# A change to a kernel

A Trainium2 kernel in raw Bass. Each change is traced through the code before it is run; then its result is given, and at the end why.

## The inputs

From the reference program:

~~~python
D_MODEL = 1024
BATCH = 1
SEQ = 1024
DEPTH = 2
DEC_BATCH = 8
DEC_SEQ = 8
PAST_LEN = 1024
PAGE_SIZE = 128
N_MIXERS = 2
N_A = (DEPTH + 1) // 2
N_B = DEPTH // 2
RW_HEAD = 64
RW_HEADS = D_MODEL // RW_HEAD
RW_DECAY_LORA = 64
RW_AAA_LORA = 64
RW_GATE_LORA = 160
RW_GN_EPS = 64e-5
ATT_GROUPS = ((128, 1), (512, 4), (2048, 16))
N_GROUPS = 3
ATT_HEADS = 8
ATT_HEAD_DIM = 64
ATT_WIDTH = ATT_HEADS * ATT_HEAD_DIM
ATT_SCALE = ATT_HEAD_DIM ** -0.5
ROT_DIM = ATT_HEAD_DIM // 4
ROPE_THETA = 500000.0
D_FF = 2816
CONV_W = 3
NORM_EPS = 1e-6
F32 = jnp.float32
kernel_name = 'hybrid_rwkv7_dilated_swa_convffn_step'
_drawn_inputs = setup_inputs
def setup_inputs(seed: int = 0) -> dict:
    key = jax.random.key(seed)
    ks = iter(jax.random.split(key, 64))
    nrm = lambda shape, scale=1.0: jax.random.normal(next(ks), shape, F32) * scale
    D = D_MODEL
    H, N = RW_HEADS, RW_HEAD
    F2 = 2 * D_FF
    wl = [min(w, PAST_LEN) for (w, _) in ATT_GROUPS]
    kvshape = lambda L: (N_B, DEC_BATCH, L, 2, ATT_HEADS, ATT_HEAD_DIM)
    return {
        'x_prompt': nrm((BATCH, SEQ, D)),
        'x_sample': nrm((DEC_BATCH, DEC_SEQ, D)),
        'state_shift': nrm((N_A, DEC_BATCH, D)),
        'state_wkv': nrm((N_A, DEC_BATCH, H, N, N), 0.3),
        'cache_kv_w128': nrm(kvshape(wl[0])),
        'cache_kv_w512': nrm(kvshape(wl[1])),
        'cache_kv_w2048': nrm(kvshape(wl[2])),
        'state_conv': nrm((DEPTH, DEC_BATCH, CONV_W - 1, F2)),
        'norm_g': 1.0 + nrm((DEPTH, 4, D), 0.05),
        'rw_mu': jax.random.uniform(next(ks), (N_A, 6, D), F32),
        'rw_wr': nrm((N_A, D, D), D ** -0.5),
        'rw_wk': nrm((N_A, D, D), D ** -0.5),
        'rw_wv': nrm((N_A, D, D), D ** -0.5),
        'rw_wo': nrm((N_A, D, D), D ** -0.5),
        'rw_w0': nrm((N_A, D), 0.5),
        'rw_w1': nrm((N_A, D, RW_DECAY_LORA), D ** -0.5),
        'rw_w2': nrm((N_A, RW_DECAY_LORA, D), 0.3 * RW_DECAY_LORA ** -0.5),
        'rw_a0': nrm((N_A, D), 0.5),
        'rw_a1': nrm((N_A, D, RW_AAA_LORA), D ** -0.5),
        'rw_a2': nrm((N_A, RW_AAA_LORA, D), 0.3 * RW_AAA_LORA ** -0.5),
        'rw_g1': nrm((N_A, D, RW_GATE_LORA), D ** -0.5),
        'rw_g2': nrm((N_A, RW_GATE_LORA, D), RW_GATE_LORA ** -0.5),
        'rw_kk': 0.85 + nrm((N_A, D), 0.05),
        'rw_ka': 1.0 + nrm((N_A, D), 0.05),
        'rw_rk': nrm((N_A, H, N), 0.1),
        'rw_lnx_g': 1.0 + nrm((N_A, D), 0.05),
        'rw_lnx_b': nrm((N_A, D), 0.02),
        'at_wqkv': nrm((N_B, D, 3 * N_GROUPS * ATT_WIDTH), D ** -0.5),
        'at_wo': nrm((N_B, ATT_WIDTH, D), ATT_WIDTH ** -0.5),
        'ff_wup': nrm((DEPTH, D, F2), D ** -0.5),
        'ff_conv_w': nrm((DEPTH, CONV_W, F2), CONV_W ** -0.5),
        'ff_conv_b': nrm((DEPTH, F2), 0.02),
        'ff_wdown': nrm((DEPTH, D_FF, D), D_FF ** -0.5),
    }
def setup_inputs(seed=0):
    import zlib
    import numpy as np
    out = dict(_drawn_inputs(seed))
    spreads = {}
    factors = {}
    for name, (base, spread) in spreads.items():
        noise = np.random.default_rng([zlib.crc32(name.encode()), seed]).standard_normal(out[name].shape)
        drawn = base * np.exp(spread * noise) if base else spread * noise
        out[name] = __import__('jax').numpy.asarray(drawn.astype(out[name].dtype))
    for name, factor in factors.items():
        out[name] = (out[name] * factor).astype(out[name].dtype)
    return out
~~~

## The kernel

This version passes the check below. Parts that the changes do not touch are left out, as marked.

~~~python
from contextlib import ExitStack
import numpy as np
import concourse.bass as bass
from concourse import mybir
F32 = mybir.dt.float32
ACT = mybir.ActivationFunctionType
ALU = mybir.AluOpType
AX = mybir.AxisListType
D, SEQ, NB, NS = 1024, 1024, 8, 8
P = 128
KT = D // P
T = SEQ + NB * NS
DFF = 2816
FT = DFF // P
PAIRS, HD, C = D // 128, 64, 64
NCH = T // C
GROUPS3 = ((128, 1), (512, 4), (2048, 16))
AP_ = 4
# ... lines 19 to 22 left out
TB = [(0, 384), (384, 384), (768, 320)]
class Machine:
    def __init__(self, nc, ctx):
# ... lines 26 to 31 left out
        self.tmp = sb("tmp", 5216)
        self.ng = sb("gains", 2 * 4 * KT)
        self.ident = sb("ident", P)
        self.ones = sb("ones", P)
        self.eps = sb("eps", 2)
        self.small = sb("small", 24)
        self.ps = ctx.enter_context(nc.psum_tensor("ps", [P, 8, 512], F32))
        self.norm_sems = [ctx.enter_context(nc.semaphore(f"norm_{n}")) for n in (
# ... lines 40 to 63 left out
    squared, summed, rooted, inverted, scaled = m.norm_sems
# ... lines 65 to 98 left out
def tail(m, a, layer, src, kt, weights, mixed, reload=None):
# ... lines 100 to 109 left out
    at = {u: n + 1 for n, u in enumerate(ups)}
    with ExitStack() as ctx:
        sem = lambda n: ctx.enter_context(nc.semaphore(f"t{layer}_{n}"))
# ... lines 113 to 115 left out
        vin = [sem(f"vec{s}") for s in range(2)]
# ... lines 117 to 123 left out
        stat, rooted, inverted, spread, applied = (sem(n) for n in ("stat", "rooted", "inverted", "spread", "applied"))
# ... lines 125 to 139 left out
        SQ, ACC, TMP = zip(buffers(m.big, 17 * T), buffers(m.tmp, 0))
# ... lines 141 to 356 left out
        def _(dve):
# ... lines 358 to 412 left out
            for f in range(FT):
# ... lines 414 to 418 left out
                for q, dst in enumerate((gate, cval)):
# ... lines 420 to 429 left out
                    for j in (1, 2):
                        for out, tap in parts:
                            dve.drain()
                            ins = dve.scalar_tensor_tensor(out=out, in0=tap(j), scalar=cw(j), in1=out, op0=ALU.mult, op1=ALU.add)
# ... lines 434 to 452 left out
def rwkv_inputs(m, a, scratch):
# ... lines 454 to 457 left out
    with ExitStack() as ctx:
        sem = lambda n: ctx.enter_context(nc.semaphore(f"in_{n}"))
# ... lines 460 to 465 left out
        lora = tiles(m.big, 16 * T, 3, T)
# ... lines 467 to 470 left out
        prev = tiles(m.tmp, KT * L1 + 48, KT, NB)
# ... lines 472 to 500 left out
        def _(dve):
# ... lines 502 to 504 left out
            for k in range(KT):
# ... lines 506 to 508 left out
                ins = dve.tensor_tensor(xs[:, :, 0], prev[:, k, :], hs[:, :, 0], ALU.subtract)
# ... lines 510 to 518 left out
        def _(pe):
            u = 0
            for j, cols in enumerate(((0, 64), (64, 128), (128, 256), (256, 288))):
                src = (0, 1, 0, 0)[j]
                lo = 64 if j == 1 else 0
# ... lines 524 to 548 left out
        def _(act):
            for j, (tile, lo, rows, func) in enumerate(((0, 0, 64, ACT.Tanh), (0, 64, 64, ACT.Copy),
                                                        (1, 0, 128, ACT.Sigmoid), (2, 0, 32, ACT.Sigmoid))):
                for b, (t0, n) in enumerate(TB):
                    act.wait_ge(product, 3 * j + b + 1)
                    act.activation(lora[lo:lo + rows, tile, t0:t0 + n], m.ps[lo:lo + rows, 3 * (j % 2) + b, 0:n],
                                   func).then_inc(copied, 1)
            with act.Fori(0, NU // 2) as i:
                for s in range(2):
                    for b, (t0, n) in enumerate(TB):
                        act.wait_ge(product, i * 6 + (12 + 3 * s + b + 1))
                        act.activation(stage[:, s, t0:t0 + n], m.ps[:, 3 * s + b, 0:n], ACT.Copy).then_inc(copied, 1)
def rwkv_core(m, a, scratch):
    nc = m.nc
    G3 = [(0, 6), (6, 12), (12, NCH)]
# ... lines 564 to 570 stand in the diff
                                                  (i, "x2"), (i, "y2")]
# ... lines 572 to 592 stand in the diff
    def numbered(first, before, after, end):
        order = list(first)
        for i in range(PAIRS):
# ... lines 596 to 598 left out
    SUMS = numbered([(0, "levels"), (0, "keys")], ["vars"], ([], ["keys"], ["W", "U"]), [(LAST, "vars")])
    ACTS = numbered([(0, "squares"), (0, "roots"), (0, "powers")], ["deviations", "deviation_roots"],
                    (["queries"], ["squares", "roots", "powers"], ["U"]), [(LAST, "deviations"), (LAST, "deviation_roots")])
    with ExitStack() as ctx:
        sem = lambda n: ctx.enter_context(nc.semaphore(f"rw_{n}"))
        ld_r = [sem(f"load_r{n}") for n in range(2)]
        consts, zeroed, ld_k, ld_v, ld_w, ld_g, ld_s, out_s = (
            sem(n) for n in ("consts", "zeroed", "load_k", "load_v", "load_lora", "load_gate", "load_state",
                             "state_out"))
        full, outd, outa, yfull, ytaken, am = (
            sem(n) for n in ("psum_full", "dve_out", "act_out", "y_full", "y_out", "level_mask"))
# ... lines 610 to 615 left out
        V, G, Kk, SG, A, LS, EP, EI, B, K = (row(m.big, n) for n in (0, 1, 2, 3, 4, 5, 6, 7, 8, 9))
        YT, SQ = row(m.big, 10), row(m.big, 11)
# ... lines 618 to 622 left out
        lora = tiles(m.big, 16 * T, 3, T)
        um, vm = (SQ[:, n * NB * HD:(n + 1) * NB * HD].rearrange("p (b v) -> p b v", b=NB) for n in range(2))
        offs = {"tmp": 0}
        def small(w):
            o = offs["tmp"]
            offs["tmp"] += w
            assert offs["tmp"] <= 5216
            return m.tmp[:, o:o + w]
# ... lines 631 to 637 left out
        lw = small(2 * P).rearrange("p (n j) -> p n j", n=2)
        lg = small(2 * P).rearrange("p (n j) -> p n j", n=2)
# ... lines 640 to 646 left out
        PW0, PA0, PKK, PKA, PRK, PLG, PLB = range(7)
        col = lambda i, j: pv[:, i, j:j + 1]
        bc = lambda ap, n: ap.unsqueeze(1).broadcast_to([ap.shape[0], n, ap.shape[1]])
        halves = ((0, 64), (64, 128))
        heads = (slice(0, 64), slice(64, 128))
        EVENTS = ("q0", "diff", "rkr", "inv", "ready")
        def prepared(i, event):
            return 5 * i + EVENTS.index(event) + 1
        def bank(i, st, g, c0=0, c1=None):
            n = G3[g][1] - G3[g][0] if c1 is None else c1
# ... lines 657 to 662 stand in the diff
            who, before = TAKEN[i, st]
            eng.wait_ge({"d": outd, "a": outa, "y": ytaken}[who], before + g + 1)
        block = ctx.enter_context(nc.Block())
        @block.sync
        def _(sp):
            def fetch(dst, n, signal):
                sp.dma_start(dst, scratch[n]).then_inc(signal, 16)
            sp.dma_start(lw, a["lw2"][0, :, 0:2, :]).then_inc(ld_w, 16)
            sp.dma_start(pv, a["pv"].rearrange("i p n -> p i n")).then_inc(consts, 16)
            fetch(Kk, PAIRS, ld_k)
# ... lines 673 to 675 left out
            for lo, hi in halves:
                sp.dma_start(lm[lo:hi], a["c_level"][lo:hi, :, lo:hi]).then_inc(consts, 16)
            fetch(Rt[0], 0, ld_r[0])
# ... lines 679 to 685 stand in the diff
                    sp.wait_ge(prep_d, prepared(i, "ready"))
                    fetch(Kk, PAIRS + i + 1, ld_k)
                    if i:
# ... lines 689 to 695 stand in the diff
                sp.dma_start(lg, a["lw2"][i, :, 2:4, :]).then_inc(ld_g, 16)
                if i:
                    sp.wait_ge(std, (i - 1) * 17 + 17)
                    sp.dma_start(a["o_state"][i - 1], sout).then_inc(out_s, 16)
                    sp.dma_start(sbc, a["s0c"][i]).then_inc(ld_s, 16)
                if i < LAST:
                    wait_full(sp, i, "vt", 2)
                    fetch(V, 2 * PAIRS + i + 1, ld_v)
            sp.wait_ge(std, LAST * 17 + 17)
            sp.dma_start(a["o_state"][LAST], sout).then_inc(out_s, 16)
            sp.wait_ge(out_s, 16 * PAIRS)
        @block.gpsimd
        def _(pool):
            pool.memset(qm, 0.0).then_inc(zeroed, 1)
            pool.wait_ge(consts, 9 * 16)
            for i in range(PAIRS):
                for g, (c0, c1) in enumerate(G3):
                    wait_taken(pool, i, "at", g)
                    pool.tensor_tensor(AMc[:, c0:c1, :], ATc[:, c0:c1, :], bc(lm[:, 0, :], c1 - c0), ALU.mult).then_inc(am, 1)
                pool.wait_ge(acts, ACTS[i, "U"])
                pool.tensor_tensor(um, bc(Us, NB), rowb.unsqueeze(2).broadcast_to([P, NB, HD]), ALU.mult)
                pool.tensor_tensor(vm, bc(VTc[:, SC, :], NB), rowb.unsqueeze(2).broadcast_to([P, NB, HD]),
# ... lines 718 to 728 stand in the diff
            def roots(j):
                act.wait_ge(small_ps, SUMS[j, "keys"])
                act.activation(rootk, m.ps[:, 6, 0:18], ACT.Sqrt).then_inc(acts, 1)
            def powers(j):
                act.wait_ge(prep_d, prepared(j, "diff"))
                act.activation(EP, LS, ACT.Exp, scale=-DEC)
                act.activation(SG, SG, ACT.Exp, scale=-DEC)
            def inverse_powers(j):
                wait_full(act, j, "bonus", 2)
                act.activation(EI, LS, ACT.Exp, scale=DEC)
                act.drain()
                act.activation(pend[j % 2][:, 0:PC], EP[:, C - 1:SEQ:C], ACT.Copy)
                act.activation(pend[j % 2][:, PC:PC + NB], EP[:, SEQ + NS - 1:T:NS], ACT.Copy).then_inc(acts, 1)
            def out(i, st, dst, scale=1.0):
                for g, (c0, c1) in enumerate(G3):
                    wait_full(act, i, st, g)
                    act.activation(dst[:, c0:c1, :], bank(i, st, g), ACT.Copy, scale=scale).then_inc(outa, 1)
            def take_y(i, g):
                t0, n = TB[g]
                act.wait_ge(yfull, 3 * i + g + 1)
                act.activation(YT[:, t0:t0 + n], flat(i, "Y", g), ACT.Copy).then_inc(ytaken, 1)
            def deviations(i):
                wait_taken(act, i, "mean", 2)
                act.activation(SQ, YT, ACT.Square).then_inc(acts, 1)
            def deviation_roots(i):
# ... lines 754 to 772 stand in the diff
                if i:
                    deviations(i - 1)
                out(i, "bt", BTc)
                if i:
                    deviation_roots(i - 1)
                out(i, "kt", KTc)
                out(i, "vt", VTc)
                act.wait_ge(prep_d, prepared(i, "ready"))
                dst = qm.rearrange("p (b x) -> p b x", x=C + NS)[:, :, 0:NS]
                act.activation(dst, Qt[i % 2][:, SEQ:T].rearrange("p (b s) -> p b s", b=NB), ACT.Copy).then_inc(acts, 1)
# ... lines 783 to 785 left out
                out(i, "bv", BVc)
# ... lines 787 to 792 left out
                out(i, "G", Gc, scale=-1.0)
                act.wait_ge(small_ps, SUMS[i, "U"])
# ... lines 795 to 810 stand in the diff
        @block.vector
        def _(dve):
            def normal_key(j):
# ... lines 814 to 825 stand in the diff
            def bonus_terms(j):
                dve.wait_ge(ld_r[j % 2], 16 * (j // 2 + 1))
                dve.drain()
                dve.scalar_tensor_tensor(out=EI, in0=Rt[j % 2], scalar=col(j, PRK), in1=Kk, op0=ALU.mult,
                                         op1=ALU.mult).then_inc(prep_d, 1)
            def inverse_norms(j):
                dve.wait_ge(acts, ACTS[j, "roots"])
                dve.tensor_scalar(invk, rootk, 1e-12, None, ALU.max)
                dve.drain()
                dve.reciprocal(invk, invk).then_inc(prep_d, 1)
            def unit_keys(j):
                for g, (t0, n) in enumerate(TB):
                    wait_full(dve, j, "kn", g)
                    dve.tensor_tensor(Qt[j % 2][:, t0:t0 + n], Qt[j % 2][:, t0:t0 + n], flat(j, "kn", g), ALU.mult).then_inc(outd, 1)
# ... lines 840 to 843 left out
                    dve.tensor_tensor(BB[j % 2][:, t0:t0 + n], V[:, t0:t0 + n], flat(j, "bonus", g), ALU.mult).then_inc(outd, 1)
# ... lines 845 to 860 left out
            def mask(i, st, which, dst):
                for g, (c0, c1) in enumerate(G3):
                    wait_full(dve, i, st, g)
                    for s0, s1, sampled in split(g):
                        ins = dve.tensor_tensor(dst[:, s0:s1, :], bank(i, st, g, s0 - c0, s1 - c0),
# ... lines 866 to 913 left out
            for i in range(PAIRS):
# ... lines 915 to 936 left out
                    dve.tensor_tensor(Xc[:, c0:c1, :], bc(two, c1 - c0), bank(i, "t0", g), ALU.subtract).then_inc(outd, 1)
# ... lines 938 to 982 left out
                for g, (c0, c1) in enumerate(G3):
# ... lines 984 to 986 left out
                    dve.tensor_tensor(r, r, bank(i, "RP", g, 0, c1 - c0), ALU.subtract).then_inc(outd, 1)
# ... lines 988 to 991 left out
                for c in range(1, PC):
                    dve.wait_ge(stp, i * 16 + c)
                    dst = Sc[:, c, :] if c < PC - 1 else sout[:, 8, :]
                    dve.scalar_tensor_tensor(out=dst, in0=m.ps[:, 6 + c % 2, 0:HD], scalar=pend[i % 2][:, c:c + 1],
                                             in1=Nc[:, c, :], op0=ALU.mult, op1=ALU.add).then_inc(std, 1)
# ... lines 997 to 999 left out
            finish(LAST)
        @block.tensor
# ... lines 1002 to 1022 stand in the diff
                    mm = pe.matmul(m.ps[:, bank_, 2 * j:2 * j + 2], src[:, t0:t0 + P], bones[:, 0:P:64], start=True, stop=True)
                mm.then_inc(small_ps, 1)
            def spread(i, st, inv):
                for g in range(3):
                    free(i, st, g)
                    for j in range(3 * g, 3 * g + 3):
                        rows = slice(0, P) if j < 8 else slice(64, P)
                        for h, r in enumerate(heads):
                            mm = pe.matmul(m.ps[r, 3 * SLOT[i, st] + g, (j - 3 * g) * P:(j - 3 * g) * P + (P if j < 8 else 64)],
                                           inv[rows, 2 * j + h:2 * j + h + 1].broadcast_to([P if j < 8 else 64, 64]),
                                           m.ident[rows, rows], start=True, stop=True)
                    mm.then_inc(full, 1)
# ... lines 1035 to 1042 left out
            def bonus(j):
# ... lines 1044 to 1056 left out
            def chunks(i, st, parts, before=None, last=NCH):
                for g, (c0, c1) in enumerate(G3):
# ... lines 1059 to 1067 left out
                    mm.then_inc(full, 1)
            def y_part(i, c, lhs, rhs, start, stop, width=(0, C)):
                g = [g for g, (c0, c1) in enumerate(G3) if c0 <= c < c1][0]
                for r in heads:
                    o = (c - G3[g][0]) * C
                    mm = pe.matmul(m.ps[r, 3 * SLOT[i, "Y"] + g, o + width[0]:o + width[1]], lhs[r], rhs[r],
                                   start=start, stop=stop, skip_group_check=True)
                return mm
            pe.wait_ge(consts, 9 * 16)
            for l in range(6):
                for r in heads:
# ... lines 1079 to 1094 stand in the diff
                pe.wait_ge(prep_d, prepared(i, "ready"))
                chunks(i, "at", [(Bc, Qch)])
                chunks(i, "kq", [(Kc, Qch)])
# ... lines 1098 to 1101 left out
                chunks(i, "bt", [(Bc, two)])
# ... lines 1103 to 1109 left out
                chunks(i, "bv", [(KQc, VTc)], lambda g: (wait_taken(pe, i, "vt", g), wait_taken(pe, i, "kq", g)))
# ... lines 1111 to 1155 left out
                for c in range(1, PC):
                    pe.wait_ge(std, i * 17 + c)
                    for r in heads:
                        mm = pe.matmul(m.ps[r, 6 + c % 2, 0:HD], Ec[r, c, :], Sc[r, c - 1, :], start=True, stop=True)
                    mm.then_inc(stp, 1)
                    if c == 1:
                        wait_taken(pe, i, "RP", 2)
# ... lines 1163 to 1174 stand in the diff
                    for r in heads:
                        mm = pe.matmul(m.ps[r, 6, :], lhs[r, SC, :], rhs[r].rearrange("p b v -> p (b v)"), start=(q == 0), stop=(q == 1))
                mm.then_inc(stp, 1)
# ... lines 1178 to 1180 left out
AO_TILE = 13
def prompt_attention(m, a, scratch):
    nc = m.nc
    SLOTS = [(i, g) for i in range(AP_) for g in range(3)]
# ... lines 1185 to 1189 left out
    TAKEN, counts = {}, {"a": 0, "d": 0}
    for s, p in PIECES:
        who = "d" if p[0] in ("rQ", "rK") else "a"
        counts[who] += 1
        TAKEN[s, p] = (who, counts[who])
    with ExitStack() as ctx:
        sem = lambda n: ctx.enter_context(nc.semaphore(f"pa_{n}"))
        consts, proj, pta, ptd, roped, kvst = (
            sem(n) for n in ("consts", "proj", "proj_act", "proj_dve", "roped", "kv_stored"))
        sfull, biased, maxed, expd, ptfull, pt, nfull, ntaken = (
            sem(n) for n in ("scores", "biased", "maxed", "exp", "pt_psum", "pt", "out_psum", "out"))
        diff, wexp = sem("diff"), sem("weight_exp")
        wl = [sem(f"wl{n}") for n in range(3)]
        bt = lambda n: m.big[:, n * T:(n + 1) * T]
        Q, K, V, R, QP, COS, SIN = [bt(0), bt(4)], [bt(1), bt(5)], bt(2), bt(3), bt(6)[:, 0:SEQ], bt(20), bt(21)
        rows = {"Q": Q, "K": K, "V": [V, V]}
        NMZ0 = [tiles(m.big, 7 * T, 3, T), tiles(m.tmp, 0, 3, SEQ)]
        NMZ12 = [tiles(m.big, 10 * T, 3, T), tiles(m.big, 17 * T, 3, T)]
        AO = tiles(m.big, AO_TILE * T, AP_, T)
# ... lines 1209 to 1211 left out
        nm = m.tmp[:, o + 512:o + 528].rearrange("p (i h) -> p i h", i=8)
        zz = m.tmp[:, o + 528:o + 544].rearrange("p (i h) -> p i h", i=8)
        Vt = m.tmp[:, o + 544:o + 544 + 8 * P].rearrange("p (n j) -> p n j", n=8)
        wt = [tiles(m.w, n * D, KT, P) for n in range(3)]
        SM = [m.w[:, 3 * D + s * 1024:3 * D + s * 1024 + 512].rearrange("p (h k) -> p h k", h=2) for s in range(2)]
# ... lines 1217 to 1237 left out
        def wait_taken(eng, s, p):
            who, count = TAKEN[s, p]
            eng.wait_ge(pta if who == "a" else ptd, count)
# ... lines 1241 to 1264 left out
        def _(pe):
# ... lines 1266 to 1283 left out
            def transposes(s, p):
# ... lines 1285 to 1287 left out
                for n in range(4 * p[1], 4 * p[1] + 4):
                    for half, lhs in stationary(V, g, n):
                        dst = m.ps[half, ring(s, p), (n % 4) * P:(n % 4 + 1) * P]
# ... lines 1291 to 1305 left out
            def scores(s, n):
                g = SLOTS[s][1]
                if n == 0:
                    pe.wait_ge(roped, 2 * s + 2)
                if 8 * s + n >= 2:
                    pe.wait_ge(biased, 8 * s + n - 1)
                for q, kt in ((0, before(g, n)), (1, n)):
                    for h in range(2):
                        r = slice(64 * h, 64 * h + 64)
                        if kt is None:
                            continue
                        lhs = tok(Q[s % 2][r], g, n) if g < 2 else QP[r, n * P:(n + 1) * P]
                        mm = pe.matmul(m.ps[:, 2 + 2 * (n % 2) + h, q * P:(q + 1) * P], lhs, tok(K[s % 2][r], g, kt),
                                       start=True, stop=True)
                mm.then_inc(sfull, 1)
            def turn(s, n):
                g = SLOTS[s][1]
                pe.wait_ge(expd, 8 * s + n + 1)
                if 8 * s + n >= 1:
                    pe.wait_ge(pt, 8 * s + n)
                for h in range(2):
                    for q in range(2):
                        if q or before(g, n) is not None:
                            mm = pe.transpose(m.ps[:, 6, (2 * h + q) * P:(2 * h + q + 1) * P],
                                              SM[n % 2][:, h, q * P:(q + 1) * P], m.ident[:, :])
                mm.then_inc(ptfull, 1)
# ... lines 1332 to 1367 left out
        def _(act):
# ... lines 1369 to 1381 left out
            def exps(s, n):
                act.wait_ge(maxed, 8 * s + n + 1)
                lo = 0 if before(SLOTS[s][1], n) is not None else P
                for h in range(2):
                    ins = act.activation(SM[n % 2][:, h, lo:2 * P], SM[n % 2][:, h, lo:2 * P], ACT.Exp,
                                         bias=nm[:, n, h:h + 1], accum_out=zz[:, n, h:h + 1])
                ins.then_inc(expd, 1)
            def take_turned(s, n):
# ... lines 1390 to 1393 left out
                lo = 0 if before(SLOTS[s][1], n) is not None else 1
# ... lines 1395 to 1417 left out
        def _(dve):
            def turned(s, p):
# ... lines 1420 to 1435 left out
            def bias(s, n):
                g = SLOTS[s][1]
                lo, k0 = (0, 0) if before(g, n) is not None else (P, 1)
# ... lines 1439 to 1442 left out
                mk = masks[:, k0:2, :].rearrange("p n k -> p (n k)") if g < 2 else masks[:, 2, :]
# ... lines 1444 to 1448 left out
            def take_values(s, n):
                i, g = SLOTS[s]
                dve.wait_ge(nfull, 8 * s + n + 1)
                src = m.ps[:, 7, 0:3 * P].rearrange("p (c q) -> p c q", c=3)
                if g == 2:
                    src = src.rearrange("p c (r j) -> p c r j", r=2)
# ... lines 1455 to 1486 left out
            for s, (i, g) in enumerate(SLOTS):
                for n in range(10):
# ... lines 1489 to 1492 left out
                    if s + 1 < NSLOT:
                        for p in STEPS[n]:
                            if p[0] in ("rQ", "rK"):
                                turned(s + 1, p)
                    if n >= 2:
                        take_values(s, n - 2)
            for n in range(10):
                merge(AP_ - 1, n)
def sampled_attention(m, a, scratch):
    nc = m.nc
    NK, CW = 9, (320, 512, 512)
# ... lines 1504 to 1514 stand in the diff
        vv = [m.big[:, o:o + w9].rearrange("p (n c) -> p n c", n=NK) for o in (2 * w9, 17 * T)]
# ... lines 1516 to 1635 stand in the diff
    with ExitStack() as ctx:
        m = Machine(nc, ctx)
        load_constants(m, a)
# ... lines 1639 to 1651 left out
def _constants():
# ... lines 1653 to 1685 left out
    turned = (e < 16)[:, None]
# ... lines 1687 to 1693 left out
    for rnd in range(NB // 2):
# ... lines 1695 to 1741 left out
    c0 = np.asarray(inp["cache_kv_w128"])[0]
# ... lines 1743 to 1754 left out
    cw, cb, st = (np.asarray(inp[n]) for n in ("ff_conv_w", "ff_conv_b", "state_conv"))
# ... lines 1756 to 1758 left out
    st = st.reshape(2, NB, 2, 2, FT, P)
# ... lines 1760 to 1778 left out
    st = o["o_state"].reshape(PAIRS, 2, HD, 9, HD).transpose(3, 0, 1, 4, 2).reshape(9, 2 * PAIRS, HD, HD)
# ... lines 1780 to 1787 left out
~~~

## The check

Each version is built for the chip and then run in the instruction-level simulator with its race detector on. The run must end, and the outputs must be finite and agree with the reference within bounds. A version can fail by a data race, a semaphore race, a deadlock, NaN or inf, wrong values, a read of memory that it has not written, or a refusal by the build. The simulator fills memory that was never written with NaN and refuses most reads of bytes that still belong to an earlier tile.

## Change 1, to the kernel above

~~~diff
--- before.py
+++ after.py
@@ -564,7 +564,7 @@
     PC = NCH - 1
     SC = NCH - 1
     LAST = PAIRS - 1
-    PIPE = [(0, "sig"), (0, "a"), (0, "kn"), (0, "bonus"), (1, "sig"), (1, "a")]
+    PIPE = [(0, "sa"), (0, "kn"), (0, "bonus"), (1, "sa")]
     for i in range(PAIRS):
         PIPE += [(i, "at"), (i, "kq")] + ([(i - 1, "mean")] if i else []) + [(i, "rb"), (i, "rk"), (i, "bt"), (i, "kt"), (i, "vt")]
         PIPE += ([(i - 1, "vn")] if i else []) + [(i, "qt"), (i, "bv"), (i, "t0"), (i, "t1"), (i, "x1"), (i, "y1"), (i, "t2"),
@@ -572,21 +572,21 @@
         PIPE += ([(i + 1, "kn")] if i < LAST else []) + [(i, "t3"), (i, "x3"), (i, "y3")]
         PIPE += ([(i + 1, "bonus")] if i < LAST else []) + [(i, "t4"), (i, "x4"), (i, "y4"), (i, "t5"), (i, "y5"), (i, "G"),
                                                             (i, "H"), (i, "E"), (i, "N"), (i, "RP"), (i, "Y")]
-        PIPE += ([(i + 2, "sig"), (i + 2, "a")] if i + 2 < PAIRS else []) + [(i, "g")]
+        PIPE += ([(i + 2, "sa")] if i + 2 < PAIRS else []) + [(i, "g")]
     PIPE += [(LAST, "mean"), (LAST, "vn")]
-    BY_ACT = {"sig", "a", "g", "bt", "kt", "vt", "qt", "bv", "G"}
+    BY_ACT = {"sa", "g", "bt", "kt", "vt", "qt", "bv", "G"}
     SLOT, BEFORE, FULL, TAKEN = {}, {}, {}, {}
     slot, last, counts = 1, {}, {"d": 0, "a": 0, "y": 0, "full": 0}
     for n, (i, st) in enumerate(PIPE):
         prev = PIPE[n - 1][1] if n else None
-        if not (n > 6 and (st == "a" or st == "g" and prev == "a" or st == "at")):
+        if not (st == "g" and prev == "sa" or st == "at"):
             slot = 1 - slot
         SLOT[i, st] = slot
         BEFORE[i, st] = last.get(slot)
         last[slot] = (i, st)
         who = "y" if st == "Y" else "a" if st in BY_ACT else "d"
         TAKEN[i, st] = (who, counts[who])
-        counts[who] += 3
+        counts[who] += 6 if st == "sa" else 3
         if st != "Y":
             FULL[i, st] = counts["full"]
             counts["full"] += 3
@@ -657,6 +657,8 @@
             return m.ps[:, 3 * SLOT[i, st] + g, c0 * C:n * C].rearrange("p (c s) -> p c s", s=C)
         def flat(i, st, g):
             return m.ps[:, 3 * SLOT[i, st] + g, 0:TB[g][1]]
+        def both(i, q):
+            return m.ps[:, 3 * SLOT[i, "sa"] + q % 3, 0:TB[q // 2][1]]
         def wait_full(eng, i, st, g):
             eng.wait_ge(full, FULL[i, st] + g + 1)
         def wait_taken(eng, i, st, g):
@@ -679,7 +681,7 @@
             fetch(V, 2 * PAIRS, ld_v)
             fetch(Rt[1], 1, ld_r[1])
             sp.dma_start(sbc, a["s0c"][0]).then_inc(ld_s, 16)
-            wait_full(sp, 0, "a", 2)
+            wait_full(sp, 0, "sa", 2)
             sp.dma_start(lw, a["lw2"][1, :, 0:2, :]).then_inc(ld_w, 16)
             for i in range(PAIRS):
                 if i < LAST:
@@ -689,7 +691,7 @@
                         sp.wait_ge(yfull, 3 * i)
                         fetch(Rt[(i + 1) % 2], i + 1, ld_r[(i + 1) % 2])
                 if i + 2 < PAIRS:
-                    wait_full(sp, i + 1, "a", 2)
+                    wait_full(sp, i + 1, "sa", 2)
                     sp.dma_start(lw, a["lw2"][i + 2, :, 0:2, :]).then_inc(ld_w, 16)
                 if i:
                     wait_full(sp, i - 1, "g", 2)
@@ -718,11 +720,15 @@
                                    ALU.mult).then_inc(masked, 1)
         @block.scalar
         def _(act):
-            def gate(i, st, dst, bias, g):
+            def gates(i):
+                for g, (t0, n) in enumerate(TB):
+                    wait_full(act, i, "sa", g)
+                    for q, (dst, bias) in enumerate(((SG, PW0), (A, PA0))):
+                        act.activation(dst[:, t0:t0 + n], both(i, 2 * g + q), ACT.Sigmoid, bias=col(i, bias)).then_inc(outa, 1)
+            def out_gate(i, g):
                 t0, n = TB[g]
-                wait_full(act, i, st, g)
-                func, extra = (ACT.Copy, {}) if bias is None else (ACT.Sigmoid, {"bias": col(i, bias)})
-                act.activation(dst[:, t0:t0 + n], flat(i, st, g), func, **extra).then_inc(outa, 1)
+                wait_full(act, i, "g", g)
+                act.activation(G[:, t0:t0 + n], flat(i, "g", g), ACT.Copy).then_inc(outa, 1)
             def squares(j):
                 act.wait_ge(prep_d, prepared(j, "q0"))
                 act.activation(EP, Qt[j % 2], ACT.Square).then_inc(acts, 1)
@@ -754,19 +760,13 @@
                 act.wait_ge(small_ps, SUMS[i, "vars"])
                 act.activation(rootv, m.ps[:, 7, 0:18], ACT.Sqrt, bias=m.eps[:, 1:2], scale=1.0 / HD).then_inc(acts, 1)
             act.wait_ge(consts, 9 * 16)
-            for g in range(3):
-                gate(0, "sig", SG, PW0, g)
-            for g in range(3):
-                gate(0, "a", A, PA0, g)
+            gates(0)
             squares(0)
             roots(0)
             powers(0)
             inverse_powers(0)
             act.wait_ge(prep_d, prepared(0, "ready"))
-            for g in range(3):
-                gate(1, "sig", SG, PW0, g)
-            for g in range(3):
-                gate(1, "a", A, PA0, g)
+            gates(1)
             act.wait_ge(zeroed, 1)
             for i in range(PAIRS):
                 ahead = i + 1 if i < LAST else None
@@ -795,16 +795,14 @@
                 act.activation(Us, m.ps[:, 7, 0:HD], ACT.Copy, scale=-1.0).then_inc(acts, 1)
                 if i + 2 < PAIRS:
                     act.wait_ge(prep_d, prepared(i + 1, "ready"))
-                    for g in range(3):
-                        gate(i + 2, "sig", SG, PW0, g)
-                    for g in range(3):
-                        gate(i + 2, "a", A, PA0, g)
+                    gates(i + 2)
                 if i:
                     act.wait_ge(done, i)
                 take_y(i, 0)
-                for g in range(3):
-                    gate(i, "g", G, None, g)
+                out_gate(i, 0)
+                out_gate(i, 1)
                 take_y(i, 1)
+                out_gate(i, 2)
                 take_y(i, 2)
             deviations(LAST)
             deviation_roots(LAST)
@@ -814,12 +812,12 @@
                 dve.wait_ge(ld_k, 16 * (j + 1))
                 dve.tensor_scalar(Qt[j % 2], Kk, col(j, PKK), None, ALU.mult).then_inc(prep_d, 1)
             def decays(j):
-                wait_taken(dve, j, "sig", 2)
+                wait_taken(dve, j, "sa", 4)
                 dve.tensor_tensor_scan(LS, reset, SG, 0.0, ALU.mult, ALU.add)
                 dve.drain()
                 dve.tensor_tensor(SG, LS, SG, ALU.subtract).then_inc(prep_d, 1)
             def keys(j):
-                wait_taken(dve, j, "a", 2)
+                wait_taken(dve, j, "sa", 5)
                 dve.tensor_scalar(EI, A, -1.0, col(j, PKA), ALU.add, ALU.mult)
                 dve.drain()
                 dve.scalar_tensor_tensor(out=Kk, in0=EI, scalar=1.0, in1=Kk, op0=ALU.add, op1=ALU.mult)
@@ -1002,21 +1000,33 @@
         def _(pe):
             def free(i, st, g):
                 if BEFORE[i, st] is not None:
-                    wait_taken(pe, *BEFORE[i, st], g)
+                    wait_taken(pe, *BEFORE[i, st], g + 3 if BEFORE[i, st][1] == "sa" else g)
             def project(i, st, g, parts):
                 t0, n = TB[g]
                 free(i, st, g)
                 for q, (lhs, rhs) in enumerate(parts):
                     mm = pe.matmul(flat(i, st, g), lhs, rhs[:, t0:t0 + n], start=(q == 0), stop=(q == len(parts) - 1))
                 mm.then_inc(full, 1)
-            def decay_gate(i, g):
+            def gates(i, g):
+                t0, n = TB[g]
                 pe.wait_ge(ld_w, 16 * (i + 1))
-                project(i, "sig", g, [(lw[0:64, 0, :], lora[0:64, 0, :])])
-            def key_gate(i, g):
-                project(i, "a", g, [(lw[64:128, 1, :], lora[64:128, 0, :])])
-            def out_gate(i, g):
-                pe.wait_ge(ld_g, 16 * (i + 1))
-                project(i, "g", g, [(lg[:, 0, :], lora[:, 1, :]), (lg[0:32, 1, :], lora[0:32, 2, :])])
+                for q in (2 * g, 2 * g + 1):
+                    if q >= 3:
+                        wait_taken(pe, i, "sa", q - 3)
+                    elif BEFORE[i, "sa"] is not None:
+                        wait_taken(pe, *BEFORE[i, "sa"], q)
+                for c in heads:
+                    for q, r in enumerate(heads):
+                        mm = pe.matmul(both(i, 2 * g + q)[c], lw[r, q, c], lora[r, 0, t0:t0 + n], start=True, stop=True)
+                mm.then_inc(full, 1)
+            def out_gate(i, g, part):
+                t0, n = TB[g]
+                if part == 0:
+                    pe.wait_ge(ld_g, 16 * (i + 1))
+                    free(i, "g", g)
+                    pe.matmul(flat(i, "g", g), lg[:, 0, :], lora[:, 1, t0:t0 + n], start=True, stop=False)
+                else:
+                    pe.matmul(flat(i, "g", g), lg[0:32, 1, :], lora[0:32, 2, t0:t0 + n], start=False, stop=True).then_inc(full, 1)
             def sums(src, bank_):
                 for j in range(9):
                     t0 = min(j * P, T - P)
@@ -1079,16 +1089,12 @@
                     mm = pe.matmul(m.ps[r, 7, l * C:(l + 1) * C], lm[r, l, :], two[r], start=True, stop=True)
             mm.then_inc(small_ps, 1)
             for g in range(3):
-                decay_gate(0, g)
-            for g in range(3):
-                key_gate(0, g)
+                gates(0, g)
             key_sums(0)
             key_norms(0)
             bonus(0)
             for g in range(3):
-                decay_gate(1, g)
-            for g in range(3):
-                key_gate(1, g)
+                gates(1, g)
             for i in range(PAIRS):
                 ahead = i + 1 if i < LAST else None
                 Qch, Rch = ch(Qt[i % 2]), ch(Rt[i % 2])
@@ -1163,12 +1169,10 @@
                     mm = y_part(i, c, Sc[:, c - 1, :], Rch[:, c, :], False, True)
                     if c in (5, 11, 15):
                         mm.then_inc(yfull, 1)
-                    if c <= 3 and i + 2 < PAIRS:
-                        decay_gate(i + 2, c - 1)
-                    if 4 <= c <= 6 and i + 2 < PAIRS:
-                        key_gate(i + 2, c - 4)
-                    if 7 <= c <= 9:
-                        out_gate(i, c - 7)
+                    if c in (1, 3, 5) and i + 2 < PAIRS:
+                        gates(i + 2, c // 2)
+                    if c in (7, 8, 9, 11, 12, 13):
+                        out_gate(i, (c - 7) // 2 if c < 10 else (c - 8) // 2, (0, 1, 0, None, 1, 0, 1)[c - 7])
                 pe.wait_ge(std, i * 17 + PC)
                 pe.wait_ge(masked, i + 1)
                 for q, (lhs, rhs) in enumerate(((BTc, um), (KTc, vm))):
@@ -1504,11 +1508,12 @@
     ROUNDS = NB // 2
     with ExitStack() as ctx:
         sem = lambda n: ctx.enter_context(nc.semaphore(f"sa_{n}"))
-        qkv_in, zeroed, vtfull, vtaken, mk, qrow, sfull, biased, maxed, expd, normed, ptfull, pt, ofull, otaken = (
-            sem(n) for n in ("qkv_in", "zeroed", "v_psum", "v_tok", "mask", "q_rows", "scores", "biased", "maxed",
-                             "exp", "normed", "pt_psum", "pt", "out_psum", "out"))
+        qkv_in, base_in, zeroed, vtfull, vtaken, queries, sfull, biased, maxed, expd, inverted, ptfull, pt, ofull, otaken, turned, placed = (
+            sem(n) for n in ("qkv_in", "mask_in", "zeroed", "v_psum", "v_tok", "queries", "scores", "biased", "maxed",
+                             "exp", "inverted", "pt_psum", "pt", "out_psum", "out", "out_turned", "placed"))
         kin = [sem(f"k{b}") for b in range(2)]
         vin = [sem(f"v{b}") for b in range(2)]
+        mk = [sem(f"mask{b}") for b in range(2)]
         AO = tiles(m.big, AO_TILE * T, AP_, T)
         w9 = NK * 512
         kt = [m.big[:, b * w9:(b + 1) * w9].rearrange("p (n k) -> p n k", n=4) for b in range(2)]
@@ -1516,120 +1521,171 @@
         small = lambda o, w: m.h[:, o:o + w]
         q12, k12, v12 = (small(768 * n, 768).rearrange("p (g c t) -> p g c t", g=3, c=AP_) for n in range(3))
         vs = small(2304, 1536).rearrange("p (g c) -> p g c", g=3)
-        qr = small(3840, 1536).rearrange("p (b g c r) -> p b g c r", b=2, g=3, c=AP_)
-        nm, zz, rz = (small(5376 + n, 1) for n in range(3))
+        qr = small(3840, ROUNDS * 768).rearrange("p (i b g c r) -> p i b g c r", i=ROUNDS, b=2, g=3, c=AP_)
+        nm, zz, rz = (small(6912 + n, 1) for n in range(3))
         ss = m.w[:, 0:sum(CW)]
         ptb = m.w[:, 1344:1344 + 12 * P].rearrange("p (n r) -> p n r", n=12)
+        outs = m.w[:, 2880:2880 + 2 * P].rearrange("p (b e) -> p b e", b=2)
         mask = m.tmp[:, 0:sum(CW)]
+        mnew = [m.tmp[:, 1344 + 192 * n:1344 + 192 * n + 192] for n in range(2)]
+        lane = lambda c: slice(32 * c, 32 * c + 32)
         block = ctx.enter_context(nc.Block())
         @block.sync
         def _(sp):
+            def keys(i, b):
+                sp.dma_start(kt[b], a["kT"][2 * i + b]).then_inc(kin[b], 16)
+            def vals(i, b):
+                sp.dma_start(vv[b], a["vc"][2 * i + b]).then_inc(vin[b], 16)
+            def by_lane(rnd, lo, hi, dst, signal):
+                src = a["c_smask"][rnd, :, lo:hi].rearrange("(b c r) k -> c b r k", b=2, c=AP_)
+                for c in range(AP_):
+                    sp.dma_start(dst[lane(c)], src[c]).then_inc(signal, 16)
+            keys(0, 0)
             for n, t in enumerate((q12, k12, v12)):
                 sp.dma_start(t.rearrange("p g c t -> p (g c) t"), scratch[n].rearrange("n p t -> p n t")).then_inc(qkv_in, 16)
-            with sp.Fori(0, ROUNDS) as i:
+            keys(0, 1)
+            by_lane(0, 0, sum(CW), mask, base_in)
+            by_lane(0, P, 320, mnew[0], mk[0])
+            for b in range(2):
+                vals(0, b)
+            by_lane(1, P, 320, mnew[1], mk[1])
+            for i in range(1, ROUNDS):
+                sp.wait_ge(sfull, i)
                 for b in range(2):
-                    sp.wait_ge(sfull, i * 1 + 1)
-                    sp.dma_start(kt[b], a["kT"][bass.ds(i * 2 + b, 1)].rearrange("a p n k -> p (a n) k")).then_inc(kin[b], 16)
-                sp.wait_ge(biased, i * 3 + 3)
-                sp.dma_start(mask, a["c_smask"][bass.ds(i, 1)].rearrange("a p k -> p (a k)")).then_inc(mk, 16)
+                    keys(i, b)
+                if i >= 2:
+                    sp.wait_ge(biased, 3 * (i - 2) + 3)
+                    by_lane(i, P, 320, mnew[i % 2], mk[i % 2])
                 for b in range(2):
-                    sp.wait_ge(ofull, i * 1 + 1)
-                    sp.dma_start(vv[b], a["vc"][bass.ds(i * 2 + b, 1)].rearrange("a p n k -> p (a n) k")).then_inc(vin[b], 16)
+                    sp.wait_ge(ofull, 2 * (i - 1) + b + 1)
+                    vals(i, b)
         @block.gpsimd
         def _(pool):
-            pool.memset(small(3840, 1536), 0.0).then_inc(zeroed, 1)
+            pool.memset(small(3840, ROUNDS * 768), 0.0).then_inc(zeroed, 1)
+            pool.wait_ge(zeroed, 1)
+            pool.memset(vs[64:P], 0.0).then_inc(zeroed, 1)
+            pool.wait_ge(zeroed, 2)
+            pool.memset(ptb[64:P, NK:12, :], 0.0).then_inc(zeroed, 1)
         @block.tensor
         def _(pe):
-            pe.sem_inc(sfull, 1)
-            pe.sem_inc(ofull, 1)
             pe.wait_ge(qkv_in, 48)
             for g in range(3):
                 for c in range(AP_):
-                    mm = pe.transpose(m.ps[0:64, g, c * P:(c + 1) * P], v12[:, g, c, :], m.ident[:, :])
+                    mm = pe.transpose(m.ps[0:64, 3 + g, c * P:(c + 1) * P], v12[:, g, c, :], m.ident[:, :])
                 mm.then_inc(vtfull, 1)
-            pe.wait_ge(vtaken, 3)
-            with pe.Fori(0, ROUNDS) as i:
-                pe.wait_ge(qrow, i * 1 + 1)
+            def scores(i):
                 for b in range(2):
-                    pe.wait_ge(kin[b], i * 16 + 16)
-                    rows = slice(64 * b, 64 * b + 64)
-                    if b == 0:
-                        pe.wait_ge(biased, i * 3 + 3)
-                    jobs = [(0, 0, P, 0, lambda c: kt[b][:, c, 0:P])]
-                    for g in range(3):
-                        jobs.append((0, P + 64 * g, 64, g, lambda c, g=g: k12[:, g, c, :]))
-                    jobs.append((1, 0, 512, 1, lambda c: kt[b][:, c, P:P + 512]))
-                    jobs.append((2, 0, 512, 2, lambda c: kt[b][:, c, P + 512:P + 1024]))
-                    for bank, c0, n, g, rhs in jobs:
+                    pe.wait_ge(kin[b], 16 * (i + 1))
+                if i == 0:
+                    pe.wait_ge(queries, 1)
+                else:
+                    pe.wait_ge(biased, 3 * i)
+                jobs = [(0, 0, P, 0, lambda b, c: kt[b][:, c, 0:P])]
+                for g in range(3):
+                    jobs.append((0, P + 64 * g, 64, g, lambda b, c, g=g: k12[:, g, c, :]))
+                jobs.append((1, 0, 512, 1, lambda b, c: kt[b][:, c, P:P + 512]))
+                jobs.append((2, 0, 512, 2, lambda b, c: kt[b][:, c, P + 512:P + 1024]))
+                for bank, c0, n, g, rhs in jobs:
+                    for b in range(2):
                         for c in range(AP_):
-                            mm = pe.matmul(m.ps[rows, bank, c0:c0 + n], qr[:, b, g, c, :], rhs(c), start=(c == 0), stop=(c == AP_ - 1))
+                            mm = pe.matmul(m.ps[lane(c), bank, c0:c0 + n], qr[:, i, b, g, c, :], rhs(b, c), start=(b == 0), stop=(b == 1))
                 mm.then_inc(sfull, 1)
-                pe.wait_ge(normed, i * 1 + 1)
+            def turn(i):
+                pe.wait_ge(expd, i + 1)
+                if i == 0:
+                    pe.wait_ge(vtaken, 3)
+                else:
+                    pe.wait_ge(pt, 4 * i)
                 cols = [(0, P)] + [(320 + P * n, P) for n in range(8)] + [(P + 64 * n, 64) for n in range(3)]
                 for n, (c0, w) in enumerate(cols):
-                    mm = pe.transpose(m.ps[0:w, 3 + n // 4, (n % 4) * P:(n % 4 + 1) * P] if n < 8 else
-                                      m.ps[0:w, 5, (n - 8) * P:(n - 7) * P], ss[:, c0:c0 + w], m.ident[:, :])
+                    mm = pe.transpose(m.ps[0:w, 3 + n // 4, (n % 4) * P:(n % 4 + 1) * P], ss[:, c0:c0 + w], m.ident[:, :])
                     if n in (3, 7, 11):
                         mm.then_inc(ptfull, 1)
+            def weigh(i, b):
+                pe.wait_ge(vin[b], 16 * (i + 1))
+                if b == 0:
+                    pe.wait_ge(zeroed, 3)
+                    pe.wait_ge(vtaken, 3)
+                    pe.wait_ge(pt, 4 * i + 4)
+                if b == 0 and i:
+                    pe.wait_ge(otaken, 2 * i)
+                for n in range(12):
+                    for c in range(AP_):
+                        rhs = vv[b][:, n, c * P:(c + 1) * P] if n < NK else vs[:, n - NK, c * P:(c + 1) * P]
+                        mm = pe.matmul(m.ps[lane(c), 6 + b, 0:P], ptb[:, n, lane(c)], rhs, start=(n == 0), stop=(n == 11))
+                mm.then_inc(ofull, 1)
+            def place(i):
                 for b in range(2):
-                    pe.wait_ge(vin[b], i * 16 + 16)
-                    for c in range(AP_):
-                        for n in range(12):
-                            if n < NK:
-                                lhs, rhs = vv[b][:, n, c * P:(c + 1) * P], ptb[:, n, 64 * b + 16 * c:64 * b + 16 * c + 16]
-                            else:
-                                lhs, rhs = vs[0:64, n - NK, c * P:(c + 1) * P], ptb[0:64, n, 64 * b + 16 * c:64 * b + 16 * c + 16]
-                            if b == 0 and c == 0 and n in (0, 4, 8):
-                                pe.wait_ge(pt, i * 4 + (n // 4 + 1 if n < 8 else 4))
-                            mm = pe.matmul(m.ps[:, 7, (4 * b + c) * 16:(4 * b + c + 1) * 16], lhs, rhs, start=(n == 0), stop=(n == 11))
-                mm.then_inc(ofull, 1)
+                    pe.wait_ge(otaken, 2 * i + b + 1)
+                    if b == 0 and i:
+                        pe.wait_ge(placed, i)
+                    mm = pe.transpose(m.ps[:, 0, b * P:(b + 1) * P], outs[:, b, :], m.ident[:, :])
+                mm.then_inc(turned, 1)
+            for i in range(ROUNDS):
+                scores(i)
+                turn(i)
+                for b in range(2):
+                    weigh(i, b)
+                place(i)
         @block.scalar
         def _(act):
             for g in range(3):
                 act.wait_ge(vtfull, g + 1)
-                act.activation(vs[0:64, g, :], m.ps[0:64, g, :], ACT.Copy).then_inc(vtaken, 1)
-            with act.Fori(0, ROUNDS) as i:
-                act.wait_ge(maxed, i * 1 + 1)
+                act.activation(vs[0:64, g, :], m.ps[0:64, 3 + g, :], ACT.Copy).then_inc(vtaken, 1)
+            for i in range(ROUNDS):
+                act.wait_ge(maxed, i + 1)
                 act.activation(ss, ss, ACT.Exp, bias=nm, accum_out=zz).then_inc(expd, 1)
                 for n, (lo, hi, bank) in enumerate(((0, 4, 3), (4, 8, 4))):
-                    act.wait_ge(ptfull, i * 3 + n + 1)
+                    act.wait_ge(ptfull, 3 * i + n + 1)
+                    if i and n == 0:
+                        act.wait_ge(ofull, 2 * i)
                     act.activation(ptb[:, lo:hi, :].rearrange("p n r -> p (n r)"), m.ps[:, bank, :], ACT.Copy).then_inc(pt, 1)
-                act.wait_ge(ptfull, i * 3 + 3)
+                act.wait_ge(ptfull, 3 * i + 3)
                 act.activation(ptb[:, 8, :], m.ps[:, 5, 0:P], ACT.Copy).then_inc(pt, 1)
                 act.activation(ptb[0:64, 9:12, :].rearrange("p n r -> p (n r)"), m.ps[0:64, 5, P:4 * P], ACT.Copy).then_inc(pt, 1)
+                act.wait_ge(inverted, i + 1)
+                for b in range(2):
+                    act.wait_ge(ofull, 2 * i + b + 1)
+                    if i:
+                        act.wait_ge(turned, i)
+                    act.activation(outs[:, b, :], m.ps[:, 6 + b, 0:P], ACT.Copy, scale=rz).then_inc(otaken, 1)
         @block.vector
         def _(dve):
             dve.wait_ge(zeroed, 1)
             dve.wait_ge(qkv_in, 48)
-            for _n in range(3):
-                dve.nop().then_inc(biased, 1)
-            with dve.Fori(0, ROUNDS) as i:
-                dve.wait_ge(sfull, i * 1 + 1)
-                for c in range(AP_):
+            for i in range(ROUNDS):
+                for b in range(2):
                     for h in range(2):
-                        for g in range(3):
-                            src = q12[64 * h:64 * h + 64, g, c, bass.ds(i * 16, 16)].rearrange("p (b t) -> p b t", b=2)
-                            r0 = (2 * c + h) * NS
-                            ins = dve.tensor_copy(qr[64 * h:64 * h + 64, :, g, c, r0:r0 + NS], src)
-                ins.then_inc(qrow, 1)
-                dve.wait_ge(mk, i * 16 + 16)
-                dve.wait_ge(sfull, i * 1 + 2)
+                        r0 = 16 * b + NS * h
+                        t0 = (2 * i + b) * NS
+                        ins = dve.tensor_copy(qr[64 * h:64 * h + 64, i, b, :, :, r0:r0 + NS], q12[64 * h:64 * h + 64, :, :, t0:t0 + NS])
+            ins.then_inc(queries, 1)
+            dve.wait_ge(base_in, 64)
+            for i in range(ROUNDS):
+                dve.wait_ge(mk[i % 2], 64 * (i // 2 + 1))
+                dve.tensor_copy(mask[:, P:320], mnew[i % 2])
+                dve.wait_ge(sfull, i + 1)
+                if i:
+                    dve.wait_ge(ptfull, 3 * i)
+                dve.drain()
                 c0 = 0
                 for n in range(3):
                     dve.scalar_tensor_tensor(out=ss[:, c0:c0 + CW[n]], in0=m.ps[:, n, 0:CW[n]], scalar=SCALE,
                                              in1=mask[:, c0:c0 + CW[n]], op0=ALU.mult, op1=ALU.add).then_inc(biased, 1)
                     c0 += CW[n]
-                dve.wait_ge(biased, i * 3 + 6)
+                dve.wait_ge(biased, 3 * i + 3)
                 dve.tensor_reduce(nm, ss, AX.X, ALU.max, negate=True).then_inc(maxed, 1)
-                dve.wait_ge(expd, i * 1 + 1)
-                dve.reciprocal(rz, zz)
-                dve.drain()
-                dve.tensor_scalar(ss, ss, rz, None, ALU.mult).then_inc(normed, 1)
-                dve.wait_ge(ofull, i * 1 + 2)
+                dve.wait_ge(expd, i + 1)
+                if i:
+                    dve.wait_ge(otaken, 2 * i)
+                dve.reciprocal(rz, zz).then_inc(inverted, 1)
+                dve.wait_ge(turned, i + 1)
                 for h in range(2):
-                    src = m.ps[64 * h:64 * h + 64, 7, 0:P].rearrange("p (b c g t) -> p b c g t", b=2, c=AP_, g=2)[:, :, :, h, :]
                     for b in range(2):
-                        dve.tensor_copy(AO[64 * h:64 * h + 64, :, bass.ds(i * 16 + (SEQ + 8 * b), NS)], src[:, b])
+                        src = m.ps[64 * h:64 * h + 64, 0, b * P:(b + 1) * P].rearrange("p (c b h t) -> p c b h t", c=AP_, b=2, h=2)
+                        t0 = SEQ + (2 * i + b) * NS
+                        ins = dve.tensor_copy(AO[64 * h:64 * h + 64, :, t0:t0 + NS], src[:, :, b, h, :])
+                ins.then_inc(placed, 1)
 def hybrid_step(nc, a):
     rkv = nc.dram_tensor("rkv_scratch", [3 * PAIRS, P, T], F32, kind="Internal").ap()
     qkv = nc.dram_tensor("qkv_scratch", [3, 3 * AP_, P, NB * NS], F32, kind="Internal").ap()
~~~

### Trace

1. The diff by hunk.
   - PIPE: `"sig"` and `"a"` become one stage `"sa"` with six units. The slot rule changes, and `counts[who] += 6`.
   - `both(i, q)` gives bank `3*SLOT + q % 3`.
   - SP: the waits that guard the `lw` reload use `"sa"`.
   - ACT: `gates`, `out_gate`, and a new order beside `take_y`.
   - DVE: waits on units 4 and 5.
   - PE: `free` with g + 3, `gates` on row tiles, `out_gate` in two parts, and a new schedule over c.
   - Sampled attention: new semaphores (`queries`, `inverted`, `turned`, `placed`, `mask_in`, two `mask`), `qr` for all rounds, `outs`, `mnew`, lanes of 32 partitions, scores in banks 0-2, turns in 3-5, values in 6-7, and turned outputs in bank 0.

2. Slots. sa0 takes slot 0, kn0 1, bonus0 0, sa1 1, and at0 keeps 1. In the loop Y takes s, sa(i+2) takes 1-s, and g(i) and at(i+1) keep 1-s. The last stage in slot 1-s before sa(i+2) is RP. Without sa, g itself flips to 1-s. Each BEFORE therefore names the real last user.

3. Units and banks. g=0 gives q=0,1 in banks 0,1. g=1 gives q=2,3 in banks 2,0. g=2 gives q=4,5 in banks 1,2. Does q=3 overwrite unread q=0? `wait_taken(pe, i, "sa", q - 3)` holds it until ACT has taken unit 0, and the same holds for 4 after 1 and 5 after 2. A successor in bank g waits for unit g+3, the last user of that bank. ACT increments `outa` in the order 0 to 5, which agrees with the count of six.

4. Row tiles. The skill page on PSUM warns against two row tiles in one bank at once. Each pair uses rows 0:64 and 64:128 with banks 0/1, 2/0, 1/2, which always differ. The two column halves of a bank come from the same row tile. This closes.

5. `out_gate` schedule: c=7 gives (0, part 0), c=8 (0,1), c=9 (1,0), c=11 (1,1), c=12 (2,0), c=13 (2,1). Each g gets a start and then a stop, with one `full`. Intervening Y and S matmuls use the other slot or banks 6 and 7, so the open group keeps its bits.

6. Could ACT and PE block each other? PE at c=3 needs unit 0, whose `full` came at c=1. ACT reaches it after ready(i+1). PE formerly waited for the same at c=4, and DVE's printed loop over c does no preparation between those points. ACT then takes Y0 (c=5), g0 (c=8), g1 (c=11), Y1 (c=11), g2 (c=13), Y2 (c=15), all in PE's order. At the start, gates(1,1) needs ready(0), whose PE inputs kn0 and bonus0 are already issued. No cycle is found.

7. Are DVE's waits enough? `decays` reads SG, units 0, 2, 4, and waits for 4. `keys` reads A, units 1, 3, 5, and waits for 5. The `lw` reload waits for the third `full` of sa, after both operands' last read. Closed.

8. Sampled layout. `qr` is 4*768 = 3072 columns, 3840 to 6912, and `nm` starts at 6912. `outs` ends at 3136 in `m.w`, which is used to at least 4608. `mnew` ends at 1728 of 5216. Row = 32c + 16b + 8h + t in `qr`, and `by_lane` puts host row (b, c, r) at 32c + 16b + r. These agree. How the builder treats a [32, K] destination with a [2, 16, K] source is not decided by the printed lines.

9. Scores accumulate b=0 and b=1 per lane. Each lane is one quadrant, and start at b=0 clears only that quadrant's bits. Earlier jobs' columns are complete and keep their data. Zero columns in `qr` keep the two batches apart.

10. Unwritten reads. `weigh` now contracts 128 rows for n = 9..11. `vs[64:P]` and `ptb[64:P, 9:12]` are zeroed by Pool, and `pe.wait_ge(zeroed, 3)` precedes the read. DVE waits for `zeroed` 1, the `qr` memset. Closed.

11. Masks. `mk[0]` reaches 64, and its second four DMAs wait for `biased` 3. DVE's copy out of `mnew[0]` precedes a drain and those three increments. Closed. `keys(i)` follows `sfull` i, and `vals(i, b)` follows `ofull` 2(i-1)+b+1. Both protect their buffers.

12. Other reuse. `ss` is rewritten after `ptfull` 3i. `ptb` waits for `ofull` 2i. Banks 6 and 7 wait for `otaken` 2i. `outs` waits for `turned` i. `rz` waits for `otaken` 2i.

13. Bank 0 has two uses: scores, and `pe.transpose(m.ps[:, 0, b * P:(b + 1) * P], outs[:, b, :], ...)`. For round 0, `turn(0)` waited for `expd` 1, so DVE's score reads are over when place(0) writes. That direction closes.

14. What protects the turned output from scores(1)? DVE does `dve.wait_ge(turned, 1)`, then four copies from `m.ps[64h:64h+64, 0, b*P:(b+1)*P]`, then `placed` 1. PE goes from `mm.then_inc(turned, 1)` straight to scores(1). Its waits are `kin[b]` >= 32 and `biased` >= 3. `biased` reached 3 before the exp of round 0. Keys(1) was sent after `sfull` 1, also before. Neither depends on the copies.

15. Its first job writes `m.ps[lane(c), 0, 0:P]`, the columns that hold the b=0 output, and the next jobs write 128 to 320, over the b=1 output in 128:256. The only PE wait on `placed` stands in `place(i)` under `if b == 0 and i`, after scores(i) has already written bank 0. The same happens at i=2, where `biased` >= 6 is again old, and at i=3.

16. Could another chain order them? After the copies DVE increments only `placed`. SP does not wait on it and neither does ACT. PE in-order issue orders only PE's own writes. The skill page on PSUM says a TensorE write beside a VectorE read in one bank and quadrant is a collision, even at disjoint columns. The pair is unordered on every schedule, for three of four rounds.

17. Weighing: the rwkv part holds. The missing order between DVE's copies out of bank 0 and the next round's scores is certain, and a race detector should meet it in round 1. Wrong values would only be its consequence. The unequal DMA shapes are a lesser, undecided risk of a refusal.

Verdict before the run: it fails with a data race (chance of passing: 4 in 100).

### Result

The version failed with a data race.

~~~text
PsumBankConflict: PSUM bank conflict (core 0): PE WRITE(ps) and the earlier DVE READ(ps) both use PSUM bank 0, partitions 0-31, and nothing orders them: the earlier instruction is DVE instruction #2134 and engine PE is only synchronized with DVE instructions through #2132.
Prior Instruction I-26312 : DVE TensorCopy out=[dt.float32@sb_big_set+15176:[[23936, 64], [1088, 4], [1, 8]]] in=[dt.float32@ps_set+144:[[4096, 64], [32, 4], [1, 8]]] 
Current Instruction I-25692 :  PE Matmult wait:S[sa_biased]>=3 out=[dt.float32@ps_set:[[4096, 32], [1, 128]]] in=[dt.float32@sb_big_set:[[23936, 128], [1, 128]], dt.float32@sb_h_set+4608:[[8704, 128], [1, 32]]] start_tensor_calc=True stop_tensor_calc=False tile_size=(128, 32) tile_position=(0, 0) 
~~~

## Trying a fix

Steps 14 and 15 found it: DVE #2134 is round 0's b=1, h=0 copy (144 = 128 + 16), and PE's write is round 1's first score, held by `sa_biased` >= 3. `scores(i)` needs `placed` >= i before its first write to bank 0.

~~~diff
--- before.py
+++ after.py
@@ -1581,4 +1581,5 @@
                 else:
                     pe.wait_ge(biased, 3 * i)
+                    pe.wait_ge(placed, i)
                 jobs = [(0, 0, P, 0, lambda b, c: kt[b][:, c, 0:P])]
                 for g in range(3):
~~~

`placed` reaches i after the last copy of round i-1, so all four copies precede the next scores in rounds 1 to 3. No cycle arises: DVE needs only `turned` i, which `place(i-1)` raised before the new wait. The older wait on `placed` becomes redundant. Banks 3 to 7 are already held by `pt`, `vtaken` and `otaken`. The remaining risk is wrong values in the new layouts, or a fault in a later round that this one hid. Chance of passing: 88 in 100.

The patched version passed the check.

The pass confirms that `placed` supplies the missing order and that the new wait brings no deadlock; the patched version was not run on a chip. It cures the fault. It also holds back the scores for banks 1 and 2, which the copies do not touch, until the copies are done. A narrower repair would issue the jobs for banks 1 and 2 first and wait just before the first job for bank 0; that was not tried.

## Why change 1 failed

The rule that decides the case is that a TensorE write and a VectorE read in one PSUM bank and quadrant need an order, whichever columns they touch. The Trainium skill's PSUM page states it. Before the change the output went to bank 7, and DVE raised `qrow` for the next round only after its copies, so PE's wait on `qrow` ordered them.

A chip would be exposed too (not run): an overlap can raise `PSUM_COLLISION` and give wrong read data, and scores written first would overwrite the output.

The trace in hindsight. The forecast of the trace was right. Steps 14 to 16 decided it.

Step 6 is false in one place: it says ACT's sequence is "all in PE's order". At c=11 PE issues the matmul that increments `yfull` for Y1 before `out_gate(1, 1)` increments `full`, whereas ACT takes g1 and then Y1. Nothing blocks, because PE needs neither read between the two.

Step 8 left open whether the builder accepts the `by_lane` copies. The simulator ran the failing version and the patched version passed, so there was no refusal. Step 6's freedom from deadlock also holds in the patched version.

To carry over. When a result is put into a PSUM bank that a later stage or round writes again, find what orders the last read of the result before that write. A wait for a count that can be reached before that read, or a wait placed after the write, does not order them.
